# A change to a kernel

A Trainium2 kernel in raw Bass. Each change is traced through the code before it is run; then its result is given, and at the end why.

## The inputs

From the reference program:

~~~python
D_MODEL = 1024
BATCH = 1
SEQ = 512
DEPTH = 1
MEM_LEN = 256
EPS = 1e-6
SSD_INNER = 2 * D_MODEL
SSD_HEAD_DIM = 64
SSD_HEADS = SSD_INNER // SSD_HEAD_DIM
SSD_GROUPS = 4
SSD_HPG = SSD_HEADS // SSD_GROUPS
SSD_STATE = 128
SSD_CONV = 5
SSD_CHUNK = 128
SSD_XBC = SSD_INNER + 2 * SSD_GROUPS * SSD_STATE
ATTN_HEAD_DIM = 64
ATTN_Q_HEADS = D_MODEL // ATTN_HEAD_DIM
ATTN_KV_HEADS = 4
ATTN_GQA = ATTN_Q_HEADS // ATTN_KV_HEADS
ATTN_WIDTH = ATTN_Q_HEADS * ATTN_HEAD_DIM
ATTN_KV_WIDTH = ATTN_KV_HEADS * ATTN_HEAD_DIM
ATTN_WINDOW = 128
ATTN_BLOCK = 128
ROPE_THETA = 10000.0
XATTN_HEADS = 4
XATTN_HEAD_DIM = D_MODEL // XATTN_HEADS
FFN_HIDDEN = ((8 * D_MODEL + 3 * 256 - 1) // (3 * 256)) * 256
IN_SPLITS = (SSD_INNER, SSD_XBC, SSD_HEADS, SSD_HEADS, ATTN_WIDTH, ATTN_KV_WIDTH, ATTN_KV_WIDTH, 2 * D_MODEL)
IN_WIDTH = SSD_INNER + SSD_XBC + 2 * SSD_HEADS + ATTN_WIDTH + 2 * ATTN_KV_WIDTH + 2 * D_MODEL
D_MIX = D_MODEL
HGRN_W = D_MIX // 2
HGRN_HEADS = 4
def setup_inputs(seed=0):
    out = dict(first_inputs(seed))
    for name, value in second_inputs(seed + 1).items():
        if name != "x":
            out[name + "_2"] = value
    return out
def setup_inputs(seed=0):
    import zlib
    import numpy as np
    out = dict(_drawn_inputs(seed))
    spreads = {}
    factors = {'ssd_norm_g': 4.028,
     'attn_sink': 8.0,
     'norm_xattn_g': 8.0,
     'norm_mem_g': 8.0,
     'norm_ffn_g': 2.973,
     'ffn1_norm_2': 5.291,
     'mix_norm_2': 2.78,
     'lb_param_2': 8.0,
     'hgrn_out_norm_2': 8.0,
     'xattn_norm_2': 8.0,
     'mem_norm_2': 8.0,
     'ffn2_norm_2': 22.592,
     'final_norm_2': 8.077}
    for name, (base, spread) in spreads.items():
        noise = np.random.default_rng([zlib.crc32(name.encode()), seed]).standard_normal(out[name].shape)
        drawn = base * np.exp(spread * noise) if base else spread * noise
        out[name] = __import__('jax').numpy.asarray(drawn.astype(out[name].dtype))
    for name, factor in factors.items():
        out[name] = (out[name] * factor).astype(out[name].dtype)
    return out
~~~

## The kernel

This version passes the check below. Parts that the changes do not touch are left out, as marked.

~~~python
from contextlib import ExitStack
import concourse.bass as bass
from concourse import mybir
F32 = mybir.dt.float32
F32R = mybir.dt.float32r
I32 = mybir.dt.int32
ACT = mybir.ActivationFunctionType
ALU = mybir.AluOpType
AX = mybir.AxisListType
P = 128
S = 512
BASE = 17408
EPS = 1e-6
# ... lines 14 to 25 left out
    def up(self, engine, name, events, by):
        if name not in self.sems:
            self.sems[name] = self.make("s_" + name)
        self.count[name] = self.count.get(name, 0) + by
        for event in events:
            self.when[event] = (self.sems[name], self.count[name])
        if by == 1:
            self.latest[engine] = (self.sems[name], self.count[name])
        return self.sems[name], by
    def at(self, *event):
        if event not in self.when:
            assert not self.full, event
            return NONE
        return self.when[event]
# ... lines 40 to 45 left out
        self.engine, self.seen = engine, {}
    def wait_ge(self, sem, n):
        if n and self.seen.get(id(sem), 0) < n:
            self.seen[id(sem)] = n
            self.engine.wait_ge(sem, n)
# ... lines 51 to 58 left out
        self.tiles, self.use, self.n = tiles, {}, 0
        self.taken, self.uses = [-1] * len(tiles), [0] * len(tiles)
    def new(self, *key, among=None):
        i = min(among or range(len(self.tiles)), key=lambda i: self.taken[i])
        self.use[key] = i, self.uses[i]
        self.taken[i] = self.n
        self.uses[i] += 1
        self.n += 1
    def __call__(self, *key):
        return self.use[key], self.tiles[self.use[key][0]]
def build(nc, io, scr):
    with ExitStack() as ctx:
        names = [0]
        def at_kb(kb, shape, dt=F32, name="t"):
            names[0] += 1
            return nc.alloc_sbuf_tensor_at(f"{name}{names[0]}", shape, dt, offset=BASE + int(round(kb * 1024)))
        T = Counts(lambda name: ctx.enter_context(nc.semaphore(name)))
        at = T.at
        bank = [ctx.enter_context(nc.psum_tensor(f"bank{i}", [P, 512], F32)) for i in range(8)]
        NR, NH = 4, 4
        raw = [at_kb(4 * i, [P, 2, 512], name="raw") for i in range(NR)]
        whi = [at_kb(16 + 4 * i, [P, 2, 512], F32R, name="whi") for i in range(NH)]
        wlo = [at_kb(32 + 4 * i, [P, 2, 512], F32R, name="wlo") for i in range(NH)]
# ... lines 82 to 88 stand in the diff
        xh = at_kb(72, [P, 8, S], F32R, name="xh")
        xl = at_kb(88, [P, 8, S], F32R, name="xl")
        R = at_kb(112, [P, S], name="R")
# ... lines 92 to 94 left out
        Rn1, Rn2, Rn3 = small[:, 8:12], small[:, 12:16], small[:, 16:20]
# ... lines 96 to 99 left out
        ident, ones, trile, trige = (cst[:, i, :] for i in range(4))
# ... lines 101 to 157 left out
        osq = at_kb(203, [P, S], name="osq")
# ... lines 159 to 161 left out
        main, side = Ring(bank[0:4]), Ring(bank[4:8])
        tmp = Ring([at_kb(104 + i * 2, [P, S], name="T") for i in range(4)])
        zb = Ring([at_kb(kb, [P, S], name="zb") for kb in (154, 156)])
        W = Ring([at_kb(182 + 2 * i, [P, S], name="W") for i in range(3)])
        def V(name, i=0, n=1):
            o = VEC[name] + i
            return vec[:, o:o + n]
        def free(ring, name, use):
            i, n = use
            return at(name, "free", (i, n - 1)) if n else NONE
# ... lines 172 to 177 left out
        def chunk(c):
            return slice(c * P, (c + 1) * P)
# ... lines 180 to 233 left out
        OPERAND = {n: (X8h, X8l) for n in ("mix", "xat", "fa", "fb", "mix2", "xat2", "fc")}
# ... lines 235 to 240 left out
        OPERAND["hfa"] = OPERAND["hfb"] = OPERAND["hfc"] = [h[:] for h in hh], [h[:] for h in hl]
        OPERAND["w2"] = [w[:] for w in wh], [w[:] for w in wl]
# ... lines 243 to 248 stand in the diff
        def step(kind, *args):
            if kind == "mark":
                pay()
            ORDER.append((kind, args))
# ... lines 253 to 255 left out
        def load_to(j):
            while loaded[0] < min(j, NS):
                step("load", loaded[0])
                loaded[0] += 1
# ... lines 260 to 320 left out
        def gemm(name, evict, last=None):
            g = G[name]
            for j, i in enumerate(g["ids"]):
                split_to(i + 3)
                if last and i == g["ids"][-1]:
                    drain(last)
# ... lines 327 to 336 left out
        def square(tag, k):
            tmp.new("sq", tag, k)
            step("square", tag, k)
# ... lines 340 to 346 stand in the diff
                    step("mark", f"R{tag}")
                    step("spread", tag)
                aged.append(second if lag == 1 else lambda: second)
            return first
        def residual(tag, base):
            def evict(m):
                k = base + m
                step("residual", tag, k)
                if tag != "fin":
# ... lines 356 to 361 stand in the diff
        step("vec")
# ... lines 363 to 370 stand in the diff
            step("x_lo", "mix", k)
            if k % 2:
                split_to(k // 2 + 1)
        step("tables")
        for j in range(3):
# ... lines 376 to 382 stand in the diff
            side.new("spread", "mix")
            step("mark", "Rmix")
            step("spread", "mix")
            step("turn_tables")
        jobs.append(lambda: [square("mix", 6), square("mix", 7)] and (lambda: first_rms))
# ... lines 388 to 414 left out
        def attention():
            for i in range(17):
                here, last = i < 16, i - 1
# ... lines 418 to 442 left out
                if k == 3:
                    side.new("pt", last, 2)
                    step("p_turn", last, 2)
                    yield
                    step("pt_out", last, 2)
                yield
                if i:
                    side.new("pv", last)
                    step("pv", last)
                if here:
# ... lines 453 to 458 stand in the diff
        step("conv_weights")
        def ev_conv(j):
# ... lines 461 to 528 left out
        def post():
# ... lines 530 to 532 left out
            def square():
# ... lines 534 to 687 left out
        def cross(tag, out):
# ... lines 689 to 708 left out
            first = start(heads((0, 1)), 2)
            gemm(f"xq{tag}1", lambda m: step("xq_out", tag, 4 + m))
            drain(first)
# ... lines 712 to 719 left out
        def ffn(tag, out):
            if tag == "fb":
# ... lines 722 to 729 stand in the diff
                        step("mark", "Rfb2")
                        step("spread", "fb2")
                        def scale():
                            tmp.new("R1")
                            side.new("spread", "fb")
                            step("mark", "Rfb")
                            step("spread", "fb")
                            step("x_scaled")
                        return scale
                    aged.append(both)
# ... lines 740 to 853 left out
        gemm("ho0", residual("xat2", 0), last=rec)
        settle()
        gemm("ho1", residual("xat2", 4))
        cross(2, "fc")
# ... lines 858 to 868 stand in the diff
        for k in range(8):
            step("out", k)
        assert ready[0] == NS and not (jobs or aged or beside or delayed or owed)
        SUMS = {tag: (acc, S) for tag in ("mix", "xat", "fa", "fb", "mix2", "xat2", "fc", "fin")}
        SUMS.update({"fb2": (R, S), "m1": (macc, 256), "m2": (macc, 256), "h": (osq, S)})
        RNS = {tag: (Rn1, 1.0 / 1024) for tag in ("xat", "fa", "fb", "xat2", "fc", "fin")}
        RNS.update({"mix": (Rn, 1.0 / 1024), "mix2": (Rn, 1.0 / 1024), "m1": (Rmn, 1.0 / 1024), "m2": (Rmn, 1.0 / 1024),
                    "h": (small[:, 20:24], 1.0 / 128)})
        RES = {"mix": (None, None, "mix"), "xat": ("bs", None, "xat"), "fa": ("heads1", None, "ffn"),
               "fb": ("fad", None, "both"), "mix2": ("fbd", 0.5, "mix_2"), "xat2": ("rec", None, "xat_2"),
               "fc": ("heads2", None, "ffn2_2"), "fin": ("fcd", 0.5, None)}
        SUM_OF = {"xat": "mo", "fa": "xo1", "fb": "fad", "mix2": "fbd", "xat2": "ho", "fc": "xo2", "fin": "fcd"}
# ... lines 881 to 887 stand in the diff
                return stg[(j // 4) % 2][:, j % 4, :]
            return BT[:, j - 16, :] if j < 20 else CT[:, j - 20, :]
        def tensor(e, w):
            def up(name, *events):
                return T.up("pe", name, events, 1)
            def mm(out, l, r, start, stop, skip=False):
                return e.matmul(out, l, r, start=start, stop=stop, skip_group_check=skip)
            def weight_tile(name, j, m):
# ... lines 896 to 901 left out
                last = i == g["ids"][-1]
# ... lines 903 to 905 left out
                for kk in range(2):
                    k = slots[i][1] + kk
                    first = j == 0 and kk == 0
# ... lines 909 to 925 left out
            def column_sums(b, sums, width):
                for c in range(width // P):
                    ins = mm(b[:, c:c + 1], sums[:, chunk(c)], ones[:, 0:1], True, True)
                return ins
            def rms(*tag):
                u, b = side("rms", *tag)
# ... lines 932 to 950 stand in the diff
                for r in (2 * pair, 2 * pair + 1):
                    h = 4 * kv + r
# ... lines 953 to 957 left out
                    mm(b[:, 0:(k1 - k0) * P], q[b0:b0 + 64, h // 2, chunk(n)], kdup[b0:b0 + 64, kv, k0 * P:k1 * P],
                       True, True).then_inc(*up("scores", ("scores", i, r)))
            def p_turn(i, j):
# ... lines 961 to 963 left out
                w.wait_ge(*at("p norm", i))
                for r in range(4):
                    ins = e.transpose(b[:, chunk(r)], p[:, r, chunk(j)], ident)
                ins.then_inc(*up("p_turn", ("p turn", i, j)))
# ... lines 968 to 985 left out
            def dt_turn():
# ... lines 987 to 990 left out
                w.wait_ge(*at("cst"))
# ... lines 992 to 1010 left out
            def state_(g, i):
# ... lines 1012 to 1016 left out
                mm(b[:], BN[:, g, chunk(c)], xw[i % 2][:], True, True).then_inc(*up("state", ("state", g, i)))
# ... lines 1018 to 1025 left out
            def difference():
                u, b = side("dT")
                w.wait_ge(*free(side, "side", u))
                w.wait_ge(*at("cst"))
# ... lines 1030 to 1059 left out
            def across_(g, c, d):
# ... lines 1061 to 1063 left out
                mm(b[:], CT[:, g, chunk(c)], (HF, HB)[d][c][:], True, True).then_inc(*up("off", ("off", g, c, d)))
# ... lines 1065 to 1072 left out
            def x_scores(tag, h, half):
# ... lines 1074 to 1081 left out
                ins.then_inc(*up("x_scores", ("x scores", tag, h, half)))
# ... lines 1083 to 1115 left out
            def ke_turn(h):
# ... lines 1117 to 1121 left out
                ins.then_inc(*up("h_tail", ("ke turn", h)))
            def h_states(h):
# ... lines 1124 to 1129 left out
                ins.then_inc(*up("h_tail", ("h states", h)))
            def h_read(h):
# ... lines 1132 to 1136 left out
                for c in range(4):
                    ins = mm(o[:, chunk(c)], vi[:, c, chunk(h)], SC[h % 2][:, c, :], True, c == 0)
                    if c:
                        ins = mm(o[:, chunk(c)], state[c][:], qb_[:, chunk(c)], False, True)
                ins.then_inc(*up("h_tail", ("h read", h)))
# ... lines 1142 to 1150 stand in the diff
                    "h_read": h_read, "h_rms": lambda h: rms("h", h), "h_spread": h_spread}
            for kind, args in ORDER:
                if kind == "mark":
                    T.mark("pe", args[0])
                elif kind in does:
                    does[kind](*args)
        def scalar(e, w):
            def up(name, *events):
                return T.up("act", name, events, 1)
            def copy(out, in_, scale=None):
# ... lines 1161 to 1168 stand in the diff
                n = sum(x[2] for x in pieces)
                w.wait_ge(*at("load", i))
                if i >= NH:
                    w.wait_ge(*at("w used", i - NH))
                copy(whi[i % NH][:, :, 0:n], raw[i % NR][:, :, 0:n]).then_inc(*up("w_hi", ("w hi", i)))
            def x_split(tag, k):
                label, scale, gain = RES[tag]
                if tag == "mix":
                    w.wait_ge(*at("vec"))
# ... lines 1178 to 1184 left out
                copy(xh[:, k, :], xT[:, k, :], g).then_inc(*up("x_hi", ("x hi", tag, k)))
            def square(tag, k):
# ... lines 1187 to 1194 left out
                elif tag == "fb2":
                    gain = V("fin", k)
                    w.wait_ge(*at("res", "fb", k))
                else:
                    w.wait_ge(*at("res", tag, k))
                e.activation(t[:, 0:wide], src, ACT.Square, scale=gain).then_inc(*up("square", ("square", tag, k)))
            def rms(*tag):
                rn, scale = RNS[tag[0]]
                w.wait_ge(*at("rms mean", *tag))
                e.activation(rn, rn, ACT.Sqrt).then_inc(*up("rms_sqrt", ("rms sqrt", *tag)))
            def two_rms():
                rms("fb")
                w.wait_ge(*at("rms2 mean"))
                e.activation(Rn2, Rn2, ACT.Sqrt).then_inc(*up("rms_sqrt", ("rms2 sqrt",)))
            def spread(tag):
                u, b = side("spread", tag)
                width = SUMS[tag][1]
# ... lines 1212 to 1217 left out
                w.wait_ge(*at("dve", f"R{tag}"))
                w.wait_ge(*at("pool", f"R{tag}"))
                w.wait_ge(*at("spread", tag))
                copy(out[:, 0:width], b[:, 0:width]).then_inc(*up("R", ("R", tag), ("side", "free", u)))
# ... lines 1222 to 1229 left out
            def v_out(m):
                u, b = main("v", m)
                w.wait_ge(*at("full", "v", m))
                w.wait_ge(*at("rn", "mix"))
# ... lines 1234 to 1251 left out
            def p_norm(i):
# ... lines 1253 to 1258 left out
                ins.then_inc(*up("p_exp", ("p norm", i)))
# ... lines 1260 to 1265 left out
            def o_out(i):
                kv, n = ITEMS[i]
                u, b = side("pv", i)
                src = b[0:64, :].rearrange("p (a b q) -> p a b q", a=2, b=2)
                w.wait_ge(*at("pv", i))
# ... lines 1271 to 1279 stand in the diff
                w.wait_ge(*at("cwh"))
                w.wait_ge(*at("conv in", j))
# ... lines 1282 to 1313 left out
            def dt():
# ... lines 1315 to 1317 left out
                e.activation(dte[:], dte[:], ACT.Exp).then_inc(*up("scan_act", ("dt exp",)))
                w.wait_ge(*at("dt eq"))
                e.activation(acu[:], dtu[:], ACT.Ln).then_inc(*up("scan_act", ("dt ln",)))
                w.wait_ge(*at("dt floor"))
                e.activation(nac[:], nac[:], ACT.Ln).then_inc(*up("scan_act", ("ln dt",)))
                e.activation(ah[:], V("alog", 0, 64), ACT.Exp).then_inc(*up("scan_act", ("a",)))
            def cum():
# ... lines 1325 to 1328 left out
                copy(acu[:], bv[:, :, 0:64]).then_inc(*up("scan_act", ("acu",)))
                copy(tot[:], bv[:, :, 64:128]).then_inc(*up("scan_act", ("tot",), ("side", "free", u)))
                w.wait_ge(*at("acu"))
                e.activation(ea[:], acu[:], ACT.Exp).then_inc(*up("scan_act", ("ea",)))
                w.wait_ge(*at("to end"))
                e.activation(wx[:], wx[:], ACT.Exp).then_inc(*up("scan_act", ("wx exp",)))
                w.wait_ge(*at("tot"))
                e.activation(eto[:], tot[:], ACT.Exp).then_inc(*up("scan_act", ("eto",)))
                for n, rows in (("cumF", slice(0, 32)), ("cumB", slice(32, 64))):
                    u, b = side(n)
                    w.wait_ge(*at(n))
                    copy(aT[rows, :], b[rows, :]).then_inc(*up("scan_act", ("aT", n), ("side", "free", u)))
                w.wait_ge(*at("aT", "cumB"))
                copy(aTs[0:64, :], aT[:]).then_inc(*up("scan_act", ("aT hi",)))
                copy(id2[0:64, :], cst[0:64, 0, 0:64]).then_inc(*up("scan_act", ("id2 half",)))
                copy(id2[64:128, :], cst[64:128, 0, 64:128]).then_inc(*up("scan_act", ("id2",)))
# ... lines 1345 to 1358 left out
            def difference():
                u, b = side("dT")
                copy(idd[0:32, :], cst[0:32, 0, 0:32]).then_inc(*up("scan_act", ("idd half",)))
                copy(idd[32:64, :], cst[32:64, 0, 32:64]).then_inc(*up("scan_act", ("idd half",)))
                copy(idd[64:128, :], cst[64:128, 0, 0:32]).then_inc(*up("scan_act", ("idd",)))
                w.wait_ge(*at("dT"))
                copy(dTs[:], b[:]).then_inc(*up("scan_act", ("dT hi",)))
# ... lines 1366 to 1464 left out
            def i_out(m):
# ... lines 1466 to 1468 left out
                w.wait_ge(*at("rn", "mix2"))
# ... lines 1470 to 1479 left out
            def ends(h):
                last = v4(bb[:, h, :])
# ... lines 1482 to 1487 left out
                e.activation(dec[:], last[:, :, 127], ACT.Exp).then_inc(*up("head_act", ("dec", h)))
# ... lines 1489 to 1494 left out
            def h_read(h):
# ... lines 1496 to 1503 left out
                e.activation(osq[:], acc[:], ACT.Square).then_inc(*up("head_act", ("h sq", h)))
            def h_gate(h):
                w.wait_ge(*at("selected", h, 6))
                w.wait_ge(*at("h read", h))
                w.wait_ge(*at("h gated", h))
                copy(wh[h][:], osq[:]).then_inc(*up("branch_hi", ("w2 hi", h)))
# ... lines 1510 to 1516 stand in the diff
                    "o_split": o_split, "dt": dt, "cum": cum, "difference": difference, "cb": cb, "state": state_, "decay": decay, "z_out": z_out,
                    "z_square": z_square, "y_mean": y_mean, "y_turn": y_turn, "bs_out": bs_out, "m_split": m_split,
# ... lines 1519 to 1521 left out
                    "h_read": h_read, "h_rms": lambda h: rms("h", h), "h_gate": h_gate, "fin_gain": fin_gain}
# ... lines 1523 to 1527 left out
        def vector(e, w):
            def up(name, *events):
                return T.up("dve", name, events, 1)
            def tt(out, a, b, op):
                return e.tensor_tensor(out, a, b, op)
            def ts(out, a, s1, s2, op0, op1=None):
                if op1 is None:
                    return e.tensor_scalar(out, a, s1, None, op0)
# ... lines 1536 to 1542 stand in the diff
                pieces, k, lo = slots[i]
                if lo != "dve":
                    return
                n = sum(x[2] for x in pieces)
                w.wait_ge(*at("w hi", i))
                tt(wlo[i % NH][:, :, 0:n], raw[i % NR][:, :, 0:n], whi[i % NH][:, :, 0:n].bitcast(F32), ALU.subtract).then_inc(
                    *up("w_lo", ("w lo", i)))
            def x_lo(tag, k):
                gain = RES[tag][2]
                g = gboth[:, k:k + 1] if gain == "both" else V(gain, k)
                w.wait_ge(*at("x hi", tag, k))
                stt(xl[:, k, :], xT[:, k, :], g, xh[:, k, :].bitcast(F32), ALU.mult, ALU.subtract).then_inc(
                    *up("x_lo", ("x lo", tag, k)))
# ... lines 1556 to 1562 stand in the diff
                tt(sums[:, 0:width], sums[:, 0:width], t[:, 0:width], ALU.add).then_inc(
                    *up("sum", ("sum", tag, k), ("tmp", "free", n)))
            def mean(*tag):
                u, b = side("rms", *tag)
                rn, scale = RNS[tag[0]]
                n = SUMS[tag[0]][1] // P
                w.wait_ge(*at("rms sum", *tag))
                ts(rn, b[:, 0:n], scale, EPS, ALU.mult, ALU.add).then_inc(
# ... lines 1571 to 1587 stand in the diff
                w.wait_ge(*at("rn", "fb"))
                w.wait_ge(*at("rms sum", "fb2"))
                stt(Rn2, b[:, 0:4], 1.0 / 1024, Rn1, ALU.mult, ALU.mult).then_inc(
                    *up("norm", ("rn2", 0), ("side", "free", u)))
                w.wait_ge(*at("rn2", 0))
                tt(Rn2, Rn2, Rn1, ALU.mult).then_inc(*up("norm", ("rn2", 1)))
                w.wait_ge(*at("rn2", 1))
                ts(Rn2, Rn2, EPS, None, ALU.add).then_inc(*up("norm", ("rms2 mean",)))
                w.wait_ge(*at("rms2 sqrt"))
# ... lines 1597 to 1604 stand in the diff
                tt(cos[:], cos[:], R[:], ALU.mult).then_inc(*up("rotated", ("cos",)))
                w.wait_ge(*at("sin in"))
                tt(sin[:], sin[:], R[:], ALU.mult).then_inc(*up("rotated", ("sin",)))
# ... lines 1608 to 1616 left out
            def score_max(i, pair):
# ... lines 1618 to 1629 left out
                for r in (2 * pair, 2 * pair + 1):
                    u, b = side("sc", i, r)
                    w.wait_ge(*at("scores", i, r))
# ... lines 1633 to 1635 left out
            def shift(i):
# ... lines 1637 to 1640 left out
                stt(s[:, 1, :], s[:, 0, :], -0.125, nsink[:, 4 * kv:4 * kv + 4], ALU.mult, ALU.min).then_inc(
                    *up("p_norm", ("p shift", i)))
                w.wait_ge(*at("p shift", i))
                tt(s[:, 2, :], V("sink", 4 * kv, 4), s[:, 1, :], ALU.add).then_inc(*up("p_norm", ("sink shift", i)))
            def p_inverse(i):
                s = st[i % 2]
                w.wait_ge(*at("p exp", i, 3))
                tt(s[:, 4, :], s[:, 3, :], s[:, 2, :], ALU.add).then_inc(*up("p_norm", ("p sum", i)))
                w.wait_ge(*at("p sum", i))
                e.reciprocal(s[:, 5, :], s[:, 4, :]).then_inc(*up("p_norm", ("p inverse", i)))
            def conv_weights():
                w.wait_ge(*at("vec"))
                ts(cwh[:], vec[:, VEC["cw"]:VEC["cw"] + 144], 0.5, None, ALU.mult).then_inc(*up("bounds", ("cwh",)))
            def conv_in(j):
# ... lines 1655 to 1657 left out
                w.wait_ge(*at("R", "mix"))
# ... lines 1659 to 1662 left out
                tt(conv_buffer(j), b[:], R[:], ALU.mult).then_inc(*up("mixer1_in", ("conv in", j), ("main", "free", u)))
# ... lines 1664 to 1674 left out
            def silu_mul(j):
# ... lines 1676 to 1678 left out
                stt(conv_buffer(j), th[:], 1.0, ac[:], ALU.add, ALU.mult).then_inc(
                    *up("silu", ("silu", j), ("tmp", "free", n), ("tmp", "free", n2)))
            def dt_turn():
                u, b = side("dt")
                w.wait_ge(*at("dt turn"))
                w.wait_ge(*at("rn", "mix"))
# ... lines 1685 to 1687 left out
            def gate(key, k):
# ... lines 1689 to 1692 left out
                w.wait_ge(*at("R", "mix"))
                tt(t[:], b[:], R[:], ALU.mult).then_inc(*up("mixer1_in", ("gate in", key, k), ("main", "free", u)))
            def gate_out(key, k):
                n, t = tmp(key, k)
                w.wait_ge(*at("gate tanh", key, k))
                ts(t[:], t[:], 0.5, 0.5, ALU.mult, ALU.add).then_inc(*up("gate_out", ("gate out", key, k)))
# ... lines 1699 to 2003 left out
            def c_out(m):
# ... lines 2005 to 2007 left out
                tt(cu[:, m, :], b[:], R[:], ALU.mult).then_inc(*up("mixer2_in", ("c out", m), ("main", "free", u)))
            def u_out(m):
# ... lines 2010 to 2013 left out
                tt(t[:], b[:], R[:], ALU.mult).then_inc(*up("mixer2_in", ("u out", m), ("main", "free", u)))
# ... lines 2015 to 2017 left out
            def u_conv(m):
# ... lines 2019 to 2023 left out
                ts(t[:], u, k2, None, ALU.mult).then_inc(*up("u_conv", ("u conv", m, 0)))
                w.wait_ge(*at("u conv", m, 0))
                stt(t[:, 1:S], u[:, 0:S - 1], k1, t[:, 1:S], ALU.mult, ALU.add).then_inc(*up("u_conv", ("u conv", m, 1)))
                w.wait_ge(*at("u conv", m, 1))
                stt(t[:, 2:S], u[:, 0:S - 2], k0, t[:, 2:S], ALU.mult, ALU.add).then_inc(*up("u_conv", ("u conv", m, 2)))
            def b_out(m):
# ... lines 2030 to 2033 left out
                tt(t[:], b[:], R[:], ALU.mult).then_inc(*up("mixer2_in", ("b in", m), ("main", "free", u)))
# ... lines 2035 to 2039 left out
            def diagonal(h):
# ... lines 2041 to 2043 left out
                w.wait_ge(*at("cst"))
                w.wait_ge(*at("diagonal", h))
                tt(SC[h % 2][:], v4(b[:]), ident.unsqueeze(1).to_broadcast([P, 4, P]), ALU.mult).then_inc(
# ... lines 2047 to 2075 left out
            def ends(h):
                last = v4(bb[:, h, :])
# ... lines 2078 to 2080 left out
                tt(v4(ke[:]), last[:, :, 127:128].to_broadcast([P, 4, P]), last, ALU.subtract).then_inc(
                    *up("head", ("ke in", h)))
            def h_states(h):
# ... lines 2084 to 2088 left out
                e.tensor_copy(state[1][:], b[:, 0:P]).then_inc(*up("head", ("h state", h, 1)))
                for c in (1, 2):
                    w.wait_ge(*at("h state", h, c))
                    ins = stt(state[c + 1][:], state[c][:], dec[:, c:c + 1], b[:, chunk(c)], ALU.mult, ALU.add)
                    if c == 1:
                        ins.then_inc(*up("head", ("h state", h, 2)))
                    else:
                        ins.then_inc(*up("head", ("h state", h, 3), ("side", "free", u)))
            def h_rms(h):
                u, b = side("rms", "h", h)
                rn, scale = RNS["h"]
                w.wait_ge(*at("rms sum", "h", h))
                ts(rn, b[:, 0:4], scale, EPS, ALU.mult, ALU.add).then_inc(
                    *up("head", ("rms mean", "h", h), ("side", "free", u)))
            def h_diag(h):
# ... lines 2104 to 2113 stand in the diff
                w.wait_ge(*at("h spread", h))
                stt(osq[:], acc[:], V("hn", h), b[:], ALU.mult, ALU.mult).then_inc(
                    *up("head", ("h normed", h), ("side", "free", u)))
            def h_gate(h):
                w.wait_ge(*at("w2 hi", h))
                tt(wl[h][:], osq[:], wh[h][:].bitcast(F32), ALU.subtract).then_inc(
                    *up("branch_lo", ("x lo", "w2", h), ("w2 lo", h)))
# ... lines 2121 to 2130 stand in the diff
                    "gate_out": gate_out, "o_split": o_split, "ba_out": ba_out, "dt": dt, "cum": cum, "difference": difference, "skip": skip,
                    "state": state_, "decay": decay, "decayed": decayed, "y_add": y_add, "across": across_, "z_silu": z_silu, "z_gate": z_gate,
# ... lines 2133 to 2144 left out
        def gpsimd(e, w):
            def up(name, *events):
                return T.up("pool", name, events, 1)
            def tt(out, a, b, op):
                return e.tensor_tensor(out, a, b, op)
            def weight(i):
# ... lines 2151 to 2157 left out
            def square(tag, k):
                n, t = tmp("sq", tag, k)
                sums, width = SUMS[tag]
                if k and (tag in ("m1", "m2", "mix") or k == 7):
                    return
                w.wait_ge(*at("square", tag, k))
                if k:
                    w.wait_ge(*at("sum", tag, k - 1))
                    tt(sums[:, 0:width], sums[:, 0:width], t[:, 0:width], ALU.add).then_inc(
                        *up("sum_pool", ("sum", tag, k), ("tmp", "free", n)))
                    return
                if tag == "m2":
                    w.wait_ge(*at("rms sum", "m1"))
# ... lines 2171 to 2176 left out
                e.tensor_copy(sums[:, 0:width], t[:, 0:width]).then_inc(
# ... lines 2178 to 2224 left out
            def ffn_gate(tag, j):
                n, t = tmp("gate", tag, j)
                w.wait_ge(*at("ffn silu", tag, j))
                w.wait_ge(*at("R", "fb2" if tag == "fb" else tag))
                tt(t[:], t[:], R[:], ALU.mult).then_inc(*up("ffn_gate", ("ffn gate", tag, j)))
# ... lines 2230 to 2253 left out
            def h_gate(h):
                w.wait_ge(*at("h normed", h))
                w.wait_ge(*at("h silu", "g", h))
                tt(osq[:], osq[:], sg[:, h, :], ALU.mult).then_inc(*up("head_pool", ("h gated", h)))
            def out(k):
                if k not in ON_POOL:
                    return
                w.wait_ge(*at("R", "fin"))
                w.wait_ge(*at("fin gain", k))
                tt(xT[:, k, :], xT[:, k, :], R[:], ALU.mult).then_inc(*up("out_pool", ("out", k)))
            does = {"w_lo": weight, "square": square, "weigh": weigh, "state": state_,
# ... lines 2265 to 2271 left out
        def sync(e, w):
            def up(name, *events):
                return T.up("sp", "d_" + name, events, 16)
            def vectors():
                e.dma_start(vec[:], io["vecs"]).then_inc(*up("vec", ("vec",)))
            def load(i):
# ... lines 2278 to 2282 left out
                for src, c0, n in pieces:
                    there = [("load", i)] if (src, c0, n) == pieces[-1] else []
                    e.dma_start(raw[i % NR][:, :, o:o + n], src[k * P:(k + 2) * P, c0:c0 + n].rearrange(
# ... lines 2286 to 2291 stand in the diff
                e.dma_start(amask[:], io["amask"]).then_inc(*up("amask", ("amask in",)))
            def tables():
                e.dma_start(cos[:], io["cos"]).then_inc(*up("cos", ("cos in",)))
                e.dma_start(sin[:], io["sin"]).then_inc(*up("sin", ("sin in",)))
# ... lines 2296 to 2326 left out
            def x_again():
                w.wait_ge(*at("y turn", 15))
                for k in range(8):
                    e.dma_start(xT[:, k, :], io["xT"][chunk(k), :]).then_inc(*up(f"x{k}", ("x again", k)))
# ... lines 2331 to 2363 left out
            def bounds():
                for other in ENGINES:
                    w.wait_ge(*at(other, "mixer2"))
                e.dma_start(lvl[:], io["lvl"].rearrange("p (a b) -> p a b", a=7)).then_inc(*up("lvl", ("lvl in",)))
            def out(k):
                w.wait_ge(*at("out", k))
                e.dma_start(io["out"][chunk(k), :], xT[:, k, :]).then_inc(*up(f"x{k}", ("out there", k)))
            does = {"vec": vectors, "load": load, "x_in": x_in, "constants": constants, "tables": tables,
# ... lines 2372 to 2413 left out
def constants():
    import numpy as np
    i = np.arange(P)
    ident = (i[:, None] == i[None, :])
    le = i[:, None] <= i[None, :]
    cst = np.concatenate([ident, np.ones((P, P)), le, le.T], axis=1).astype(np.float32)
# ... lines 2420 to 2437 left out
def kernel(**inputs):
# ... lines 2439 to 2461 left out
    io = {k: nc.dram_tensor("in_" + k, v.shape, F32, kind="ExternalInput").ap() for k, v in arrays.items()}
    io["out"] = nc.dram_tensor("out_0", (1024, S), F32, kind="ExternalOutput").ap()
# ... lines 2464 to 2469 left out
~~~

## The check

Each version is built for the chip and then run in the instruction-level simulator with its race detector on. The run must end, and the outputs must be finite and agree with the reference within bounds. A version can fail by a data race, a semaphore race, a deadlock, NaN or inf, wrong values, a read of memory that it has not written, or a refusal by the build. The simulator fills memory that was never written with NaN and refuses most reads of bytes that still belong to an earlier tile.

## Change 1, to the kernel above

~~~diff
--- before.py
+++ after.py
@@ -82,7 +82,6 @@
         vec = at_kb(48, [P, NVEC], name="vec")
         cst = at_kb(50, [P, 4, P], name="cst")
         amask = at_kb(52, [P, 384], name="amask")
-        identr = at_kb(53.5, [P, P], F32R, name="identr")
         Rm = at_kb(54, [P, 256], name="Rm")
         dtr = at_kb(55, [P, 4, 64], name="dtr")
         xT = at_kb(56, [P, 8, S], name="xT")
@@ -243,6 +242,7 @@
         def turn_of(i):
             return (i + 2) % 10
         ORDER = []
+        ON_POOL = (0, 3)
         loaded, ready = [0], [0]
         clock, pace = [0.0], [0.5]
         jobs, aged, beside, late, delayed, tails, owed = [], [], [], [], [], [], []
@@ -340,7 +340,6 @@
         def norm(tag, lag=1, among=None):
             def first():
                 side.new("rms", tag, among=among)
-                tmp.new("diag", tag)
                 step("rms", tag)
                 def second():
                     side.new("spread", tag, among=among)
@@ -356,6 +355,8 @@
                     step("x_split", tag, k)
                     soon(1, "x_lo", tag, k)
                 square(tag, k)
+                if tag == "fin" and k in ON_POOL:
+                    step("fin_gain", k)
                 if tag == "fb":
                     square("fb2", k)
             return evict
@@ -363,8 +364,8 @@
         load_to(1)
         for k in range(8):
             step("x_in", k)
-            if k % 2:
-                load_to(1 + k // 2)
+            if k in (1, 3, 5):
+                load_to(2 + k // 2)
         step("constants")
         for k in range(8):
             step("x_split", "mix", k)
@@ -376,7 +377,6 @@
             jobs.append(lambda j=j: [square("mix", 2 * j), square("mix", 2 * j + 1)])
         def first_rms():
             side.new("rms", "mix")
-            tmp.new("diag", "mix")
             step("rms", "mix")
             return first_spread
         def first_spread():
@@ -453,6 +453,7 @@
                     step("p_inverse", i)
                 yield
             step("o_out", 15)
+        step("sinks")
         step("mark", "qkv")
         pace[0], clock[0] = 1.0, 0.75
         att = start(attention(), 3.0)
@@ -722,8 +723,6 @@
                 def first():
                     side.new("rms", "fb")
                     side.new("rms", "fb2")
-                    tmp.new("diag", "fb2")
-                    tmp.new("diag", "fb")
                     step("two_rms")
                     def both():
                         side.new("spread", "fb2")
@@ -858,11 +857,9 @@
         ffn("fc", "fin")
         pay()
         settle()
-        for k in (0, 3, 6):
-            step("fin_gain", k)
         side.new("rms", "fin")
-        tmp.new("diag", "fin")
-        step("rms", "fin")
+        side.new("last", "fin")
+        step("rms_last")
         side.new("spread", "fin")
         step("mark", "Rfin")
         step("spread", "fin")
@@ -881,7 +878,6 @@
         BEFORE = {"xat": "x again", "fa": "xat", "fb": "fa", "mix2": "fb", "xat2": "mix2", "fc": "xat2", "fin": "fc"}
         SILU = {"q": (hq_, 0.5 * 128 ** -0.5), "g": (sg, 0.5)}
         LEVEL = (64, 32, 16, 8, 4, 2, 1)
-        ON_POOL = (0, 3, 6)
         ENGINES = ("pe", "act", "dve", "pool")
         def conv_buffer(j):
             if j < 16:
@@ -932,19 +928,31 @@
                 sums, width = SUMS[tag[0]]
                 w.wait_ge(*at("cst"))
                 w.wait_ge(*free(side, "side", u))
-                w.wait_ge(*at("sum", *tag, 7) if tag[0] != "h" else at("h sq", tag[1]))
+                if tag[0] == "h":
+                    w.wait_ge(*at("h sq", tag[1]))
+                else:
+                    w.wait_ge(*at("sum", tag[0], 6 if tag[0] == "fin" else 7))
                 column_sums(b, sums, width).then_inc(*up("rms_sum", ("rms sum", *tag)))
+            def rms_last():
+                rms("fin")
+                n, t = tmp("sq", "fin", 7)
+                u, b = side("last", "fin")
+                w.wait_ge(*free(side, "side", u))
+                w.wait_ge(*at("square", "fin", 7))
+                column_sums(b, t, S).then_inc(*up("rms_sum", ("last sum",)))
+            def across_partitions(b, rn, width):
+                for c in range(width // P):
+                    ins = e.transpose(b[:, chunk(c)], rn[:, c:c + 1].to_broadcast([P, P]), ident)
+                return ins
             def two_rms():
                 rms("fb")
                 rms("fb2")
             def spread(tag):
                 u, b = side("spread", tag)
-                d, t = tmp("diag", tag)
-                width = SUMS[tag][1]
                 w.wait_ge(*free(side, "side", u))
-                w.wait_ge(*at("diag", tag))
-                mm(b[:, 0:width], ones, t[:, 0:width], True, True).then_inc(
-                    *up("spread", ("spread", tag), ("tmp", "free", d)))
+                w.wait_ge(*at("rn", tag))
+                across_partitions(b, Rn3 if tag == "fb2" else RNS[tag][0], SUMS[tag][1]).then_inc(
+                    *up("spread", ("spread", tag)))
             def scores(i, pair):
                 kv, n = ITEMS[i]
                 k0, k1 = keys(i)
@@ -1142,9 +1150,9 @@
             def h_spread(h):
                 u, b = side("hsp", h)
                 w.wait_ge(*free(side, "side", u))
-                w.wait_ge(*at("h diag", h))
-                mm(b[:], ones, osq[:], True, True).then_inc(*up("h_tail", ("h spread", h)))
-            does = {"mm": weight_tile, "rms": rms, "two_rms": two_rms, "spread": spread, "scores": scores, "p_turn": p_turn,
+                w.wait_ge(*at("rn", "h", h))
+                across_partitions(b, RNS["h"][0], S).then_inc(*up("h_tail", ("h spread", h)))
+            does = {"mm": weight_tile, "rms": rms, "rms_last": rms_last, "two_rms": two_rms, "spread": spread, "scores": scores, "p_turn": p_turn,
                     "pv": pv, "turn": turn, "dt_turn": dt_turn, "cum": cum, "cb": cb, "state": state_, "difference": difference, "seg": seg, "within": within_,
                     "across": across_, "y_turn": y_turn, "x_scores": x_scores, "x_turn": x_turn, "x_pv": x_pv,
                     "diagonal": diagonal, "select": select, "ke_turn": ke_turn, "h_states": h_states,
@@ -1161,8 +1169,10 @@
                 if scale is None:
                     return e.activation(out, in_, ACT.Copy)
                 return e.activation(out, in_, ACT.Copy, scale=scale)
-            def first():
-                w.wait_ge(*at("vec"))
+            def x_in(k):
+                if k in (0, 2, 4):
+                    e.dma_start(xT[:, k, :], io["xT"][chunk(k), :]).then_inc(*T.up("act", f"d_x_early{k}", [("x in", k)], 16))
+            def sinks():
                 copy(nsink[:], V("sink", 0, 16), -1.0).then_inc(*up("nsink", ("nsink",)))
             def weight(i):
                 pieces, k, lo = slots[i]
@@ -1271,9 +1281,6 @@
                 copy(q[0:64, 2 * kv:2 * kv + 2, chunk(n)], src[:, :, 0, :]).then_inc(*up("o_out", ("o half", i)))
                 copy(q[64:128, 2 * kv:2 * kv + 2, chunk(n)], src[:, :, 1, :]).then_inc(
                     *up("o_out", ("o out", i), ("side", "free", u)))
-            def identity():
-                w.wait_ge(*at("cst"))
-                copy(identr[:], ident).then_inc(*up("scan_act", ("identr",)))
             def conv_first(j):
                 n, ac = tmp("ac", j)
                 w.wait_ge(*free(tmp, "tmp", n))
@@ -1510,7 +1517,7 @@
             def fin_gain(k):
                 w.wait_ge(*at("res", "fin", k))
                 copy(xT[:, k, :], xT[:, k, :], V("fin_2", k)).then_inc(*up("fin_gain", ("fin gain", k)))
-            does = {"vec": first, "constants": identity, "w_hi": weight, "x_split": x_split, "square": square, "rms": rms,
+            does = {"x_in": x_in, "sinks": sinks, "w_hi": weight, "x_split": x_split, "square": square, "rms": rms, "rms_last": lambda: rms("fin"),
                     "two_rms": two_rms, "spread": spread, "q_out": q_out, "k_out": k_out, "v_out": v_out,
                     "rotate": rotate, "p_exp": p_exp, "p_norm": p_norm,
                     "pt_out": pt_out, "o_out": o_out, "conv_first": conv_first, "silu": silu, "turned": turned, "dt_out": dt_out, "gate_tanh": gate_tanh,
@@ -1536,7 +1543,7 @@
                 return e.tensor_scalar(out, a, s1, s2, op0, op1)
             def stt(out, a, s, b, op0, op1):
                 return e.scalar_tensor_tensor(out, a, s, b, op0, op1)
-            def first():
+            def sinks():
                 w.wait_ge(*at("vec"))
                 tt(gboth[:], V("fin", 0, 8), V("ffn1_2", 0, 8), ALU.mult).then_inc(*up("bounds", ("gboth",)))
             def weight(i):
@@ -1556,7 +1563,7 @@
             def square(tag, k):
                 n, t = tmp("sq", tag, k)
                 sums, width = SUMS[tag]
-                if k == 0 or tag in ("m1", "m2") or (k < 7 and tag != "mix"):
+                if k == 0 or tag in ("m1", "m2") or (k < 7 and tag != "mix") or tag == "fin":
                     return
                 w.wait_ge(*at("square", tag, k))
                 w.wait_ge(*at("sum", tag, k - 1))
@@ -1571,17 +1578,16 @@
                     *up("norm", ("rms mean", *tag), ("side", "free", u)))
                 w.wait_ge(*at("rms sqrt", *tag))
                 e.reciprocal(rn, rn).then_inc(*up("norm", ("rn", *tag)))
-            def diagonals(tag, rn):
-                n, t = tmp("diag", tag)
-                w.wait_ge(*free(tmp, "tmp", n))
-                w.wait_ge(*at("rn", tag))
-                w.wait_ge(*at("cst"))
-                for c in range(SUMS[tag][1] // P):
-                    ins = ts(t[:, chunk(c)], ident, rn[:, c:c + 1], None, ALU.mult)
-                ins.then_inc(*up("norm", ("diag", tag)))
-            def rms(tag):
-                mean(tag)
-                diagonals(tag, RNS[tag][0])
+            def rms_last():
+                u, b = side("rms", "fin")
+                w.wait_ge(*at("rms sum", "fin"))
+                ts(Rn2, b[:, 0:4], 1.0 / 1024, EPS, ALU.mult, ALU.add).then_inc(*up("norm", ("rn2", 3)))
+                u, b = side("last", "fin")
+                w.wait_ge(*at("rn2", 3))
+                w.wait_ge(*at("last sum"))
+                stt(Rn1, b[:, 0:4], 1.0 / 1024, Rn2, ALU.mult, ALU.add).then_inc(*up("norm", ("rms mean", "fin")))
+                w.wait_ge(*at("rms sqrt", "fin"))
+                e.reciprocal(Rn1, Rn1).then_inc(*up("norm", ("rn", "fin")))
             def two_rms():
                 mean("fb")
                 u, b = side("rms", "fb2")
@@ -1597,8 +1603,6 @@
                 e.reciprocal(Rn3, Rn2).then_inc(*up("norm", ("rn2", 2)))
                 w.wait_ge(*at("rn2", 2))
                 tt(Rn3, Rn3, Rn1, ALU.mult).then_inc(*up("norm", ("rn", "fb2")))
-                diagonals("fb2", Rn3)
-                diagonals("fb", Rn1)
             def turn_tables():
                 w.wait_ge(*at("cos in"))
                 w.wait_ge(*at("R", "mix"))
@@ -2104,10 +2108,6 @@
                 rn = RNS["h"][0]
                 w.wait_ge(*at("rms sqrt", "h", h))
                 e.reciprocal(rn, rn).then_inc(*up("head", ("rn", "h", h)))
-                w.wait_ge(*at("rn", "h", h))
-                for c in range(4):
-                    ins = ts(osq[:, chunk(c)], ident, rn[:, c:c + 1], None, ALU.mult)
-                ins.then_inc(*up("head", ("h diag", h)))
             def h_norm(h):
                 u, b = side("hsp", h)
                 w.wait_ge(*at("h o", h))
@@ -2121,10 +2121,11 @@
             def out(k):
                 if k in ON_POOL:
                     return
-                w.wait_ge(*at("R", "fin"))
+                u, b = side("spread", "fin")
+                w.wait_ge(*at("spread", "fin"))
                 w.wait_ge(*at("res", "fin", k))
-                stt(xT[:, k, :], xT[:, k, :], V("fin_2", k), R[:], ALU.mult, ALU.mult).then_inc(*up("out", ("out", k)))
-            does = {"vec": first, "w_lo": weight, "x_lo": x_lo, "square": square, "rms": rms, "two_rms": two_rms,
+                stt(xT[:, k, :], xT[:, k, :], V("fin_2", k), b[:], ALU.mult, ALU.mult).then_inc(*up("out", ("out", k)))
+            does = {"sinks": sinks, "w_lo": weight, "x_lo": x_lo, "square": square, "rms": mean, "rms_last": rms_last, "two_rms": two_rms,
                     "turn_tables": turn_tables, "rotated": rotated, "score_max": score_max,
                     "shift": shift, "p_inverse": p_inverse, "conv_weights": conv_weights,
                     "conv_in": conv_in, "conv": conv, "silu_mul": silu_mul, "dt_turn": dt_turn, "gate": gate,
@@ -2286,6 +2287,8 @@
                         "(a p) n -> p a n", p=P)).then_inc(*up(f"load{i % NR}", *there))
                     o += n
             def x_in(k):
+                if k in (0, 2, 4):
+                    return
                 e.dma_start(xT[:, k, :], io["xT"][chunk(k), :]).then_inc(*up(f"x{k}", ("x in", k)))
             def constants():
                 e.dma_start(cst[:], io["cst"].rearrange("p (a b) -> p a b", a=4)).then_inc(*up("cst", ("cst",)))
~~~

### Trace

1. Hunks in order.
- `identr` is dropped, 512 B per partition at 53.5 KiB.
- `ON_POOL` becomes (0, 3), from (0, 3, 6).
- The `tmp.new("diag", ...)` calls go from `norm`, `first_rms`, the fb pair and the ending.
- `fin_gain` is stepped inside `evict`.
- Loads 1 to 3 move earlier among the `x_in` steps.
- A `sinks` step sets `nsink` and `gboth` before attention.
- The ending gets `side.new("last", "fin")` and `rms_last`.
- PE: `rms` for fin waits for sum 6, `rms_last` sums tile 7, and `spread` and `h_spread` become transposes of a broadcast column.
- ACT: DMAs `x_in` for k 0, 2, 4 on `d_x_early{k}`; `identity` goes.
- DVE: the diagonals go, `rms_last` uses Rn2 and Rn1, and `out` reads the fin spread bank.
- SP skips `x_in` 0, 2, 4.

2. Is the input still loaded exactly once? ACT issues k = 0, 2, 4 and SP issues 1, 3, 5, 6, 7. Each raises `("x in", k)` by 16 on its own semaphore. ACT may issue HWDGE DMAs. Later `("x again", k)` uses `d_x{k}`, a different semaphore for 0, 2, 4, so no wait mixes the two. The loads run `load_to(1)`, then 2, 3, 4 at k = 1, 3, 5. Those are slots 0 to 3 of `NR = 4`, each a first use, so nothing is overwritten.

3. Can ACT read `vec` early in `sinks`, whose wait was dropped? `x_split` for mix contains `w.wait_ge(*at("vec"))` and runs earlier in the same ACT stream. DVE keeps its own wait. `nsink` is produced before `att = start(attention(), 3.0)`, and `gboth` long before tag fb, so the step precedes both consumers.

4. `identr` and its write both vanish. ACT also loses its wait for `cst`. Its later copies from `cst` into `id2` follow waits for `cumF`, `cumB` and `aT`. The `idd` copies come in `difference`, after that chain. PE waited for `cst` in its first `rms`, so the order carries through. Any other reader of `identr` would stand in omitted lines; none is printed.

5. Does the new transpose compute the same broadcast? It uses `e.transpose(b[:, chunk(c)], rn[:, c:c + 1].to_broadcast([P, P]), ident)`. By out = in.T @ identity, out[i, j] = sum over k of rn[k, c] * ident[k, j] = rn[j, c], the same on every row i. For c = 0, 1, 2, 3 this fills columns 0:128 to 384:512. With m1 or m2, width 256 gives c = 0, 1. Operands are fp32 in SBUF, and the output is fp32 in one bank. Each transpose may clear the bank's written-bits, but nothing in that bank accumulates. The values are right.

6. Who writes rn first? `mean` ends with `("rn", *tag)`, and PE waits for `at("rn", tag)`. For fb2, `Rn3` is signalled as `("rn", "fb2")`. For heads `("rn", "h", h)` precedes `h_spread`. `ident` is covered by the `cst` wait in PE `rms`.

7. rn is now read by PE, where DVE read it before. Can a later `mean` overwrite it first? Rn1 is reused by a following norm only after R, the residuals and the sums, which depend on the spread. Head h+1 and m2 write small[:, 20:24] and Rmn after their own `rms sum`. PE completes matmuls in program order, so this holds if spread h (or m1) stands earlier in ORDER. The scheduling lines for those pairs are left out and stay undecided.

8. osq: PE column sums read it. `h_norm` on DVE overwrites it after `at("h spread", h)`, a later PE instruction, so the removed diagonal leaves no gap.

9. fin statistics. Pool copies k = 0 and adds k = 1 to 6, returning at `k == 7`; DVE returns for fin. PE waits for `("sum", "fin", 6)` and sums acc, then waits for `("square", "fin", 7)` and sums t. DVE forms Rn2 = A/1024 + EPS, waits for rn2 3, then Rn1 = B/1024 + Rn2. ACT takes the root after `("rms mean", "fin")`, and DVE inverts after `rms sqrt`. The total covers eight tiles with EPS once. Neither side bank nor the tmp tile is released, but only `side.new("spread", "fin")` follows. In a ring of four it takes a slot other than the two just taken.

10. fin_gain: in `evict`, the square of k is stepped before the gain, both on ACT, so the square takes the unscaled value. Pool multiplies 0 and 3 by R; DVE handles 1, 2, 4, 5, 6, 7 with gain and spread. k = 6 is written once.

11. Which accesses touch the fin spread bank? PE increments `("spread", "fin")` on its last transpose. ACT then does `w.wait_ge(*at("spread", tag))` and `copy(out[:, 0:width], b[:, 0:width])`, reading all 512 columns of 128 partitions. DVE `out(1)` does `w.wait_ge(*at("spread", "fin"))`, waits for `res fin 1`, and reads `b[:]`, the same bank. Does anything put one after the other? ACT's `at("dve", "Rfin")` takes the DVE state at the mark, which stands before the outs in ORDER. DVE formerly waited for `("R", "fin")`, ACT's completion; that wait is gone for DVE. `res fin` is long since met.

12. So the same increment releases both engines, and both stream the same 2 KiB bank in all four quadrants. The Trainium skill's PSUM page says ScalarE and VectorE reading one bank and quadrant at once raise PSUM_COLLISION, read against read included, and can return wrong data. ACT's copy takes several hundred ns and DVE's first out is about as long, so the overlap is practically certain unless something delays one engine. Six DVE outs follow one another, and even a delayed ACT copy would land in one of them.

13. Is the DVE operand set itself legal? One tensor input is from PSUM (`b[:]`) and one from SBUF (`xT`), with a pointer scalar from `vec`; that is allowed. Only the sharing of the bank is wrong.

14. Weighing: the arithmetic, first reads, slots and DMAs come out consistent. The Rmn and head-rn reuse is possible but hangs on unseen order. The unordered ACT and DVE reads of the fin spread bank are visible in printed lines and occur on every schedule. The forecast is a PSUM bank conflict at the end of the kernel, tempered by the fact that both accesses are reads and a detector that ignores read pairs would let it pass.

Verdict before the run: it fails with a data race (chance of passing: 42 in 100).

### Result

The version failed with a data race.

~~~text
PsumBankConflict: PSUM bank conflict (core 0): DVE READ(bank7) and the earlier Activation READ(bank7) both use PSUM bank 7, partitions 0-31, and nothing orders them: the earlier instruction is Activation instruction #1480 and engine DVE is only synchronized with Activation instructions through #1479.
Prior Instruction I-5191 : ACT Activation wait:S[s_spread]>=11 out=[dt.float32@R21_69_set:[[512, 128], [1, 512]]] in=[dt.float32@bank7_set:[[512, 128], [1, 512]], 0, 1, 0] func=ActivationFunctionType.Copy  update:S[s_R]++1
Current Instruction I-9001 : DVE TensorScalarPtr wait:S[s_res]>=50 out=[dt.float32@xT18_66_set+512:[[4096, 128], [1, 512]]] in=[dt.float32@xT18_66_set+512:[[4096, 128], [1, 512]], dt.float32@vec13_61_set+81:[[448, 128], [1, 1]], dt.float32@bank7_set:[[512, 128], [1, 512]]] op0=AluOpType.mult reverse0=False op1=AluOpType.mult reverse1=False apply_transpose=False is_tensor_scalar_addr=False is_scalar_tensor_tensor=True is_tensor_tensor_scan=False negate_second_output=False  update:S[s_out]++1
~~~

## Trying a fix

Steps 11 and 12 found this. ACT's `copy(out[:, 0:width], b[:, 0:width])` is #1480, waiting `s_spread` >= 11; DVE's first `out` reads bank7 knowing ACT only through #1479. A repair must separate the readers: a fourth side bank filled by PE keeps DVE independent of R, which waiting for `("R", "fin")` would not.

~~~diff
--- before.py
+++ after.py
@@ -862,4 +862,5 @@
         step("rms_last")
         side.new("spread", "fin")
+        side.new("spread out", "fin")
         step("mark", "Rfin")
         step("spread", "fin")
@@ -954,4 +955,8 @@
                 across_partitions(b, Rn3 if tag == "fb2" else RNS[tag][0], SUMS[tag][1]).then_inc(
                     *up("spread", ("spread", tag)))
+                if tag == "fin":
+                    u, b = side("spread out", "fin")
+                    w.wait_ge(*free(side, "side", u))
+                    across_partitions(b, Rn1, S).then_inc(*up("spread", ("spread out",)))
             def scores(i, pair):
                 kv, n = ITEMS[i]
@@ -2122,6 +2127,6 @@
                 if k in ON_POOL:
                     return
-                u, b = side("spread", "fin")
-                w.wait_ge(*at("spread", "fin"))
+                u, b = side("spread out", "fin")
+                w.wait_ge(*at("spread out"))
                 w.wait_ge(*at("res", "fin", k))
                 stt(xT[:, k, :], xT[:, k, :], V("fin_2", k), b[:], ALU.mult, ALU.mult).then_inc(*up("out", ("out", k)))
~~~

ACT now reads the bank of `("spread", "fin")` and DVE the bank of `("spread out", "fin")`. The four last allocations take the four side slots, and PE raises the second count after the first. The new risk is the fourth slot: its earlier tile must have been released, likely by an ACT copy for fc. The message comes at the first final output, so earlier faults are unlikely; one in the remaining outputs could still show. Chance of passing: 90 in 100.

The patched version passed the check.

The run confirms that separate banks remove the conflict, and the check finds no further fault behind it; the patched version was not run on a chip. This cures the fault: ACT and DVE stay unordered but read different banks. It costs four more PE transposes and the fourth side slot. Restoring DVE's `("R", "fin")` wait would also do, but gives up that overlap. The slot's earlier release was guessed at left-out lines.

## Why change 1 failed

Two engines may not use one PSUM bank and quadrant at once, reads against reads included. The rule comes from the message and the Trainium skill's PSUM page, which reports PSUM_COLLISION and wrong read data, so a chip would be harmed when the two reads overlap (not run). Before the change DVE waited for `("R", "fin")`, raised by ACT's copy, and read `R` in SBUF.

The trace in hindsight. The forecast was right, and steps 11 and 12 decided it.

Step 7 left the reuse of `Rmn` and the head columns open on omitted scheduling lines. The patched version keeps those lines and passes, so the checker sees no race there; the chip stays unproved. The doubt in step 14 about a detector that ignores read pairs is settled: it reports them. Step 4 also rested on omitted lines for other readers of `identr`; the build accepted the version.

To carry over. When a reader is moved from an SBUF copy to the PSUM bank it was copied from, check that the dropped wait on the copy did not also keep two engines from using one quadrant of that bank at once; two unordered reads conflict too.
